# A change to a kernel

A Trainium2 kernel in raw Bass. Each change is traced through the code before it is run; then its result is given, and at the end why.

## The inputs

From the reference program:

~~~python
D_MODEL = 1024
BATCH = 1
SEQ = 256
DEPTH = 1
D_MIX = D_MODEL
D_ATT = D_MIX // 2
ATT_HEAD_DIM = 64
ATT_HEADS = D_ATT // ATT_HEAD_DIM
D_MLSTM = D_MIX - D_ATT
MLSTM_HEADS = 4
MLSTM_HEAD_DIM = D_MLSTM // MLSTM_HEADS
IN_WIDTH = 3 * D_ATT + 4 * D_MLSTM + 2 * MLSTM_HEADS
MOBA_BLOCK = 256
MOBA_TOPK = 3
MOBA_Q_CHUNK = 32
ROPE_THETA = 10000.0
MLSTM_CHUNK = 128
CONV_WIDTH = 4
N_GROUPS = 4
EXPERTS_PER_GROUP = 8
N_EXPERTS = N_GROUPS * EXPERTS_PER_GROUP
TOP_K_EXPERTS = 2
D_EXPERT = 512
MOE_BLOCK_ROWS = 256
NORM_EPS = 1e-6
NEG_INF = -1e30
DEPTH_2 = 2
N_MEM = 256
EPS = 1e-6
SEQ_WIDTH = 2 * D_MODEL
XA_HEADS = 4
XA_HEAD_DIM = D_MODEL // XA_HEADS
XA_WIDTH = XA_HEADS * XA_HEAD_DIM
MIX_WIDTH = SEQ_WIDTH + XA_WIDTH
GLA_HEADS = 4
GLA_DK = (D_MODEL // 2) // GLA_HEADS
GLA_DV = SEQ_WIDTH // GLA_HEADS
GLA_RANK = 16
GLA_TAU = 16.0
GLA_CHUNK = 64
S5_GROUP = 16
S5_GROUPS = SEQ_WIDTH // S5_GROUP
S5_STATE = 64
S5_CHUNK = 128
S5_DT_MIN = 1e-3
S5_DT_MAX = 1e-1
def setup_inputs(seed=0):
    out = dict(first_inputs(seed))
    for name, value in second_inputs(seed + 1).items():
        if name != "x":
            out[name + "_2"] = value
    return out
def setup_inputs(seed=0):
    import zlib
    import numpy as np
    out = dict(_drawn_inputs(seed))
    spreads = {}
    factors = {'norm1_g': 5.428,
     'conv_b': 8.0,
     'attn_out_g': 7.101,
     'mlstm_out_g': 8.0,
     'norm2_g': 3.912,
     'b_rg': 8.0,
     'b_re': 7.808,
     'norm_w_2': 3.109,
     'mem_norm_w_2': 8.0,
     'gla_gate_bias_2': 2.916,
     'gla_out_norm_w_2': 6.811,
     's5_lam_re_2': 200.0,
     's5_b_glu_2': 64.0,
     'final_norm_w_2': 22.489,
     's5_lam_im_2': 25.304,
     's5_log_step_2': 27.68,
     's5_b_re_2': 35.664,
     's5_b_im_2': 35.544,
     's5_c_re_2': 35.08,
     's5_c_im_2': 35.136}
    for name, (base, spread) in spreads.items():
        noise = np.random.default_rng([zlib.crc32(name.encode()), seed]).standard_normal(out[name].shape)
        drawn = base * np.exp(spread * noise) if base else spread * noise
        out[name] = jnp.asarray(drawn.astype(out[name].dtype))
    for name, factor in factors.items():
        out[name] = (out[name] * factor).astype(out[name].dtype)
    return out
~~~

## The kernel

This version passes the check below. Parts that the changes do not touch are left out, as marked.

~~~python
from contextlib import ExitStack
import numpy as np
import concourse.bass as bass
from concourse import mybir
F32 = mybir.dt.float32
F32R = mybir.dt.float32r
BF16 = mybir.dt.bfloat16
I32 = mybir.dt.int32
U32 = mybir.dt.uint32
ALU = mybir.AluOpType
ACT = mybir.ActivationFunctionType
AX = mybir.AxisListType.X
P = 128
TOK = 256
# ... lines 15 to 68 left out
class Core:
    def __init__(self, nc, ctx, dram):
# ... lines 71 to 78 left out
        self.sin = self.sb("sin", [P, TT, 32])
        self.cos = self.sb("cos", [P, TT, 32])
        self.mod = self.sb("mod", [P, 32])
        self.ps = ctx.enter_context(nc.psum_tensor("ps", [P, 8, 512], F32))
        self.stage_sems = None
        self.landed = [self.sem(f"weights_landed_{j}") for j in range(RING)]
        self.tile_done = self.sem("tile_done")
        self.stage_sems = []
    def sb(self, name, shape, dt=F32, ctx=None):
        return (ctx or self.ctx).enter_context(self.nc.sbuf_tensor(name, shape, dt))
    def sem(self, name):
        if self.stage_sems is None:
            return self.ctx.enter_context(self.nc.semaphore(name))
        self.stage_sems.append(self.nc.alloc_semaphore(name))
        return self.stage_sems[-1]
# ... lines 94 to 168 left out
class TwoBanks:
    def __init__(self, k, name, pieces, first=0):
        self.k, self.pieces, self.first = k, [p.split(":") for p in pieces.split()], first
        self.at = {p: i for i, (p, _owner) in enumerate(self.pieces)}
        self.piece_done = k.sem(f"{name}_piece_done")
        self.emptied = {e: k.sem(f"{name}_emptied_{e}") for e in sorted({o for _p, o in self.pieces})}
# ... lines 175 to 190 left out
        return self.piece_done, sum(self.tile(q) is None for q, _o in self.pieces[:self.at[p] + 1])
# ... lines 192 to 196 left out
    w, bank = k.slot(n), banks.bank(p)
# ... lines 198 to 207 left out
def ada_tile(k, banks, pe, m, crep):
# ... lines 209 to 212 left out
    w, bank = k.slot(TILE_OF[p]), banks.bank(p)
    for i in range(2):
        for j in range(4):
            last = pe.matmul(bank[32 * j:32 * j + 32, :], crep[:, 2 * j + i, :], w[:, 2 * j + i, :],
                             start=(i == 0), stop=(i == 1), skip_group_check=True)
# ... lines 218 to 224 left out
        last = pe.matmul(banks.bank(p)[:, f:f + 1], part[:, f * P:(f + 1) * P], k.c("quarters")[:, 0:1],
                         start=True, stop=True)
# ... lines 227 to 233 left out
def stage_mix(k, a):
    nc, d = k.nc, k.dram
    with ExitStack() as ctx:
        sb = lambda n, s, dt=F32: k.sb(n, s, dt, ctx=ctx)
# ... lines 238 to 271 left out
        names = ("small_in", "mix_const_in", "pos_in", "rows_in", "x_in", "mem_in", "w_gate_in", "cexp_ready", "crep_ready",
                 "x_summed", "x_rstd_ready", "x_scaled", "x_turned", "hT_ready",
                 "mem_summed", "mem_rstd_ready", "mem_scaled", "mem_turned", "memT_ready", "angles_ready", "tables_ready",
                 "f_ready", "f_exp", "q4_zeroed", "m_ready", "e_ready", "quads_ready", "rotated", "qk_turned", "qkT_ready",
# ... lines 276 to 279 left out
        (small_in, mix_const_in, pos_in, rows_in, x_in, mem_in, wg_in, cexp_ready, crep_ready, x_summed,
         x_rstd_ready, x_scaled, x_turned, hT_ready, mem_summed, mem_rstd_ready, mem_scaled, mem_turned, memT_ready,
         angles_ready, tables_ready, f_ready, f_exp, q4_zeroed, m_ready, e_ready, quads_ready, rotated, qk_turned, qkT_ready,
# ... lines 283 to 285 left out
         h_by_dve, h_by_act, gain_ready) = (k.sem(n) for n in names)
# ... lines 287 to 294 left out
        with nc.Block() as block:
# ... lines 296 to 334 left out
            def _(pe):
# ... lines 336 to 349 left out
                for kk in range(KD):
                    for g in range(2):
                        last = pe.matmul(banks.bank("GT")[32 * g:32 * g + 4, 0:TOK], w_gate[:, kk, 4 * g:4 * g + 4],
                                         k.hT[:, kk, :], start=(kk == 0), stop=(kk == KD - 1), skip_group_check=True)
# ... lines 354 to 367 left out
                pe.wait_ge(rotated, TT)
# ... lines 369 to 464 left out
                def out_half(i, t, n):
                    k.wait_tile(pe, TILE_OF[f"O{n}"])
                    w = k.slot(TILE_OF[f"O{n}"])
                    for kk in range(4 * i, 4 * i + 4):
                        last = pe.matmul(k.ps[:, 2 * n + t, :], mixT[:, kk, t * P:(t + 1) * P], w[:, kk, :],
                                         start=(kk == 0), stop=(kk == KD - 1), skip_group_check=True)
# ... lines 471 to 502 left out
            def _(act):
# ... lines 504 to 529 left out
                act.activation(k.sin[:], red, ACT.Sin).then_inc(tables_ready, 1)
# ... lines 531 to 624 left out
            def _(dve):
# ... lines 626 to 727 left out
                for t in range(TT):
# ... lines 729 to 731 left out
                    cos, sin = k.cos[:, t, :], k.sin[:, t, :]
                    for g in range(2):
                        dve.tensor_tensor(dst[:, :, g, :], src[:, :, g, :], bc(cos, 1, 16), ALU.mult)
                        dve.tensor_tensor(swp[:, :, g, :], src[:, :, 1 - g, :], bc(sin, 1, 16), ALU.mult)
                    dve.drain()
                    dve.tensor_tensor(dst[:, :, 0, :], dst[:, :, 0, :], swp[:, :, 0, :], ALU.subtract)
                    dve.tensor_tensor(dst[:, :, 1, :], dst[:, :, 1, :], swp[:, :, 1, :], ALU.add).then_inc(rotated, 1)
# ... lines 739 to 886 left out
        last = act.activation(k.hT[:, f, t * P:(t + 1) * P], a["turned_x"](t)[:, f, :], ACT.Identity,
                              bias=k.mod[:, 16 + f:17 + f], scale=k.mod[:, 24 + f:25 + f])
# ... lines 889 to 891 left out
        last = dve.tensor_scalar(k.hT[:, f, t * P:(t + 1) * P], a["turned_x"](t)[:, f, :], k.mod[:, 24 + f:25 + f],
                                 k.mod[:, 16 + f:17 + f], ALU.mult, ALU.add)
# ... lines 894 to 919 left out
        last = dve.tensor_scalar(a["selw"][:, b, t, :], k.c("iota32"), a["rank"][:, t, e], a["comb"][:, t, e],
                                 ALU.is_equal, ALU.mult)
    last.then_inc(a["sel_ready"], 1)
def route_programs(k, a, ctx):
    sb = lambda name, s, dt=F32: k.sb(name, s, dt, ctx=ctx)
# ... lines 925 to 938 left out
    (zeroed, logits_copied, logits_turned, gap_ready, exp_done, chosen_ready, ranked,
     h_turned, h_copied, first_sel_ready) = (k.sem(n) for n in names)
# ... lines 941 to 952 left out
    def tensor(pe):
# ... lines 954 to 977 left out
        for t in range(TT):
            for n in range(2):
                rows = slice(64 * n, 64 * n + 64)
                pe.matmul(k.ps[:, 2 * t + n, :], a["selT"][rows, 1, 0:64].bitcast(BF16), a["y"][rows, :].bitcast(BF16),
                          start=True, stop=False, skip_group_check=True)
# ... lines 983 to 1081 left out
def stage_experts(k, a):
    Q = D // 4
    with ExitStack() as ctx:
        sb = lambda name, s, dt=F32: k.sb(name, s, dt, ctx=ctx)
# ... lines 1086 to 1091 left out
        (done, xg_ready, silu_done, act_ready, act_turned, act_t_ready, turn_begun, selT_done, selT_ready,
         y_ready, part_done, part_taken) = (k.sem(n) for n in names)
# ... lines 1094 to 1113 left out
        with k.nc.Block() as block:
# ... lines 1115 to 1146 left out
            def _(pe):
# ... lines 1148 to 1153 left out
                def scatter(b, t, stop=False):
                    for g in range(4):
                        last = pe.matmul(acc(g, t), selT[group(g), b, t * P:(t + 1) * P], y[group(g), :],
                                         start=False, stop=stop, skip_group_check=True)
# ... lines 1158 to 1298 left out
def stage_first_end(k, a):
    with ExitStack() as ctx:
# ... lines 1301 to 1303 left out
        x_ready, xg_ready, summed, rstd_ready, scaled, turned, half_done, vm_out = (
            k.sem(s) for s in ("moe_added", "x_gained", "end_summed", "end_rstd_ready", "end_scaled", "end_turned",
                               "vm_half_done", "vm_half_out"))
        kept = k.sem("s5_kv_kept")
# ... lines 1308 to 1310 left out
        with k.nc.Block() as block:
# ... lines 1312 to 1339 left out
            def _(act):
                for t in range(TT):
                    for i, (sem, src, junk) in enumerate(((x_ready, k.x, sq), (xg_ready, xg, sq_g))):
                        act.wait_ge(sem, t + 1)
                        act.activation(junk[:, t], src[:, t], ACT.Square, accum_out=ss[:, t, i:i + 1]).then_inc(summed, 1)
                for t in range(TT):
                    act.wait_ge(*((half_done, 1) if t == 0 else (k.tile_done, T_END_FIRST + 1)))
# ... lines 1347 to 1364 left out
            def _(pe):
                k.wait_tile(pe, T_END_FIRST)
                w = k.slot(T_END_FIRST)
                def memory_half(t, kks):
                    for kk in kks:
                        last = pe.matmul(k.ps[:, 6 + t, :], k.memT[:, kk, t * P:(t + 1) * P], w[:, kk, :],
                                         start=(kk == 0), stop=(kk == KD - 1), skip_group_check=True)
                    return last
                memory_half(0, range(KD)).then_inc(half_done, 1)
# ... lines 1374 to 1381 left out
def first_block(k, a):
    with ExitStack() as ctx:
        rows = k.hold_rows(("b_g1", "b_g2"), ctx)
        a |= {
# ... lines 1386 to 1390 left out
            "first_landed": k.sem("first_expert_tile_landed"),
            "expert_landed": [k.sem(f"expert_landed_{r}") for r in range(N_ROOM)],
            "w_router": k.sb("w_router", [P, KD, 36], ctx=ctx), "b_router": k.sb("b_router", [P, 36], ctx=ctx),
            "w_router_in": k.sem("w_router_in"), "b_router_in": k.sem("b_router_in"), "norm_f_in": k.sem("norm_f_in"),
            "sel_ready": k.sem("sel_ready"), "xg_done": k.sem("xg_done"),
            "logits_done": k.sem("logits_done"), "passes_ready": k.sem("passes_ready"),
# ... lines 1397 to 1400 left out
        a["mem_tile"], a["mem_tile_in"] = k.sb("mem_tile", [P, TILE + 32], ctx=ctx), k.sem("mem_tile_in")
# ... lines 1402 to 1411 left out
        a["parts_in"] = [k.sem(f"mem_part_in_{b}") for b in range(2)]
# ... lines 1413 to 1417 left out
class Strassen:
    PLACE = {"p1": (0, 0), "p6": (0, 1), "p5": (1, 0), "p7": (1, 1), "p4": (2, 0), "p3": (3, 0), "p2": (3, 1)}
    PRODUCTS = ("p1", "p6", "p5", "p7", "p4", "p3", "p2")
    def __init__(self, k, name, first, weight_sums, fresh):
        self.k, self.first, self.weight_sums, self.fresh = k, first, weight_sums, fresh
        self.weights_ready = k.sem(f"{name}_weights_ready")
# ... lines 1424 to 1455 left out
class GateTiles(Strassen):
    def __init__(self, k, rows, row_sums, weight_sums, ctx):
        super().__init__(k, "glu", T_GLU, weight_sums, 2)
        self.rows, self.row_sums = rows, row_sums
        self.rows_ready, self.bank_done, self.bank_read, self.gate_summed = (
            k.sem(f"glu_{n}") for n in ("rows_ready", "bank_done", "bank_read", "summed"))
# ... lines 1462 to 1469 left out
    def pe_tile(self, pe, i):
# ... lines 1471 to 1475 left out
        for p in self.PRODUCTS:
# ... lines 1477 to 1480 left out
            for kk in range(4):
                last = pe.matmul(self.sum_of(p), rows[:, kk, :], w[:, kk, :], start=(r == 0 and kk == 0 and h == 0),
                                 stop=(r == 1 and kk == 3), skip_group_check=True)
# ... lines 1484 to 1518 left out
class TokenTiles(Strassen):
    def __init__(self, k, name, first, src, row_sums, weight_sums, quarters, spare):
# ... lines 1521 to 1523 left out
        (self.rows_ready, self.part_done, self.p1_out, self.c11_out, self.u2_out, self.c22_out, self.rest_out) = (
            k.sem(f"{name}_{n}") for n in ("rows_ready", "part_done", "p1_out", "c11_out", "u2_out", "c22_out", "rest_out"))
# ... lines 1526 to 1531 left out
    def pe_products(self, pe, i, bank, products, start):
        factors = self.factors(i, self.rows_of(), self.row_sums)
        for h, p in enumerate(products):
            rows, w = factors[p]
            for kk in range(4):
                last = pe.matmul(self.ps(bank, h), rows[:, kk, :], w[:, kk, :], start=(start and h == 0 and kk == 0),
                                 stop=(kk == 3), skip_group_check=True)
# ... lines 1539 to 1575 left out
class OutProjection(Strassen):
    def __init__(self, k, name, first, zT, bases, row_sums, weight_sums, ctx, fresh=2, sq=None):
# ... lines 1578 to 1580 left out
        self.rows_ready = [k.sem(f"{name}_out_rows_ready_{kb}") for kb in range(3)]
        self.bank_done = k.sem(f"{name}_out_bank_done")
        self.added = k.sem(f"{name}_out_added")
        self.summed = k.sem(f"{name}_out_squared")
# ... lines 1585 to 1588 left out
        self.rstd_ready = k.sem(f"{name}_out_rstd_ready")
# ... lines 1590 to 1602 left out
    def pe_tile(self, pe, i, products=Strassen.PRODUCTS):
# ... lines 1604 to 1609 left out
        for p in products:
            rows, w = factors[p]
            for kk in range(4):
                last = pe.matmul(self.sum_of(n, p), rows[:, kk, :], w[:, kk, :],
                                 start=(first and kk == 0 and self.PLACE[p][1] == 0), stop=(self.ends(i) and kk == 3),
                                 skip_group_check=True)
# ... lines 1616 to 1667 left out
def stage_gla_layer(k, a):
    with ExitStack() as ctx:
        sb = lambda n, s: k.sb(n, s, ctx=ctx)
# ... lines 1671 to 1683 left out
        lr, li, ls, th, red, redc, t1, t2, ar, ai = (sb(f"s5_{x}", [P, 64]) for x in (
# ... lines 1685 to 1691 left out
        c_ready, coef_ready = k.sem("s5_c_ready"), k.sem("s5_coef_ready")
        c_in, c_out = [k.sem(f"s5_c_in_{h}") for h in range(3)], [k.sem(f"s5_c_out_{b}") for b in range(4)]
# ... lines 1694 to 1713 left out
        (low_in, half_done, z_silu, out_dve, out_act, r_done, rT_ready, g_pre, abs_ready, log_ready, g_ready, cum_done, exp_done,
         dec_ready, turned, qkT_ready, att_done, att_ready, upd_done, state_ready, tile_out, o_ready, o_copied, summed,
         rstd_ready, gated, o_turned, z_ready, scored, max_ready, xa_exp_done, p_ready, p_turned, pT_ready,
         xa_out) = (k.sem(n) for n in names)
        lam_in, dt_ready, args_ready, trig_ready, ab_ready, ab_turned, ab_copied, ab_out, s5_scaled, s5_turned = (
            k.sem(x) for x in ("lam_in", "dt_ready", "s5_args_ready", "s5_trig_ready", "s5_ab_ready", "s5_ab_turned",
                               "s5_ab_copied", "s5_ab_out", "s5_norm_scaled", "s5_norm_turned"))
        keys_done, keys_out = k.sem("s5_keys_half_done"), k.sem("s5_keys_out")
# ... lines 1722 to 1734 left out
        def wait_half(engine, i):
            if i % 2:
                engine.wait_ge(k.tile_done, T_GLA + i // 2 + 1)
            else:
                engine.wait_ge(half_done, 1 if i == 0 else 2 + (i - FM) // 2)
# ... lines 1740 to 1743 left out
        with k.nc.Block() as block:
# ... lines 1745 to 1767 left out
            def _(pe):
                def half(i):
# ... lines 1770 to 1786 left out
                    last.then_inc(k.tile_done if h else half_done, 1)
                def intra(t):
                    for h in range(4):
                        last = pe.matmul(lo[:, h, :], att[:, 2 * h + t, :], v[:, t, h * 512:(h + 1) * 512],
                                         start=True, stop=(t == 0), skip_group_check=True)
                    return last
                def inter(t):
                    for h in range(4):
                        last = pe.matmul(lo[:, h, :], qT[:, h, t * P:(t + 1) * P], state[:, h, :],
                                         start=False, stop=True, skip_group_check=True)
# ... lines 1797 to 1930 left out
            def _(act):
# ... lines 1932 to 1991 left out
                for i, (bank, sem, value) in enumerate(((1, keys_done, 1), (4, k.tile_done, T_S5 + 1))):
                    act.wait_ge(sem, value)
# ... lines 1994 to 2113 left out
                    if m % 2:
                        last.then_inc(gated, 1)
                dve.drain()
                dve.wait_ge(trig_ready, 1)
                dve.tensor_tensor(ab[:, 0, :], ar[:], a["decay"][:], ALU.mult)
                dve.tensor_tensor(ab[:, 1, :], ai[:], a["decay"][:], ALU.mult)
                dve.tensor_tensor(t1[:], lr[:], lr[:], ALU.mult)
                dve.tensor_tensor(t2[:], li[:], li[:], ALU.mult)
                dve.drain()
                dve.sem_inc(ab_ready, 1)
                dve.tensor_tensor(a["decay"][:], a["decay"][:], a["decay"][:], ALU.mult)
                dve.tensor_scalar(ar[:], ab[:, 0, :], -1.0, None, ALU.add)
                dve.tensor_tensor(t1[:], t1[:], t2[:], ALU.add)
                dve.drain()
                dve.reciprocal(t1[:], t1[:])
                dve.tensor_tensor(th[:], ar[:], lr[:], ALU.mult)
                dve.tensor_tensor(red[:], ab[:, 1, :], li[:], ALU.mult)
                dve.tensor_tensor(redc[:], ab[:, 1, :], lr[:], ALU.mult)
                dve.tensor_tensor(t2[:], ar[:], li[:], ALU.mult)
                dve.drain()
                dve.tensor_tensor(th[:], th[:], red[:], ALU.add)
                dve.tensor_tensor(redc[:], redc[:], t2[:], ALU.subtract)
                dve.drain()
                pairs = lambda x: x.rearrange("p (q j) -> p q j", j=4)
                coef_re, coef_im = a["coef"][:, 0], a["coef"][:, 1]
                dve.tensor_tensor(coef_re[:, :, 0, :], pairs(th[:]), pairs(t1[:]), ALU.mult)
                dve.tensor_tensor(coef_im[:, :, 0, :], pairs(redc[:]), pairs(t1[:]), ALU.mult)
                dve.drain()
                dve.tensor_tensor(pairs(th[:]), coef_re[:, :, 0, :], pairs(ab[:, 0, :]), ALU.mult)
                dve.tensor_tensor(pairs(t2[:]), coef_im[:, :, 0, :], pairs(ab[:, 1, :]), ALU.mult)
                dve.tensor_tensor(pairs(red[:]), coef_re[:, :, 0, :], pairs(ab[:, 1, :]), ALU.mult)
                dve.tensor_tensor(pairs(redc[:]), coef_im[:, :, 0, :], pairs(ab[:, 0, :]), ALU.mult)
                dve.drain()
                dve.tensor_tensor(coef_re[:, :, 1, :], pairs(th[:]), pairs(t2[:]), ALU.subtract)
                dve.tensor_tensor(coef_im[:, :, 1, :], pairs(red[:]), pairs(redc[:]), ALU.add)
                dve.drain()
                dve.tensor_scalar(a["coef"][:, 2:4], a["coef"][:, 0:2], -1.0, None, ALU.mult).then_inc(coef_ready, 1)
                for r in range(2):
                    dve.wait_ge(o_turned, KD * (r + 1))
                    dve.tensor_copy(zT[:, 8 * r:8 * r + 8, :], fm(lo)).then_inc(z_ready, 1)
                    dve.drain()
                    out.dve_rows(dve, r)
                for i in range(2):
                    out.sum_weights(dve, i)
                dve.wait_ge(scored, 1)
                dve.tensor_reduce(mx[:], s_ps[:], AX, ALU.max)
                dve.drain()
                dve.tensor_scalar(mx[:], mx[:], -1.0 / 16.0, None, ALU.mult).then_inc(max_ready, 1)
                dve.wait_ge(xa_exp_done, 1)
                dve.reciprocal(rs[:], rs[:])
                dve.drain()
                for i in range(8):
                    last = dve.tensor_scalar(p[:, i, :], p[:, i, :], rs[:, i:i + 1], None, ALU.mult)
                last.then_inc(p_ready, 1)
                dve.wait_ge(p_turned, 1)
                dve.tensor_copy(pT, t_ps).then_inc(pT_ready, 1)
                out.sum_weights(dve, 2)
                dve.wait_ge(xa_out, 1)
                z = zT[:, 16:24, :]
                dve.tensor_tensor(z, z, fm(hi), ALU.mult).then_inc(z_ready, 1)
                dve.drain()
                out.dve_rows(dve, 2)
                out.sum_weights(dve, 3)
                out.dve_add(dve, 0)
                out.sum_weights(dve, 4)
                out.sum_weights(dve, 5)
                out.dve_add(dve, 1)
                for j, t in enumerate((1, 0)):
                    dve.wait_ge(out.rstd_ready, j + 1)
                    dve.tensor_scalar(xn[:, t, :], k.x[:, t, :], out.rstd[:, t:t + 1], None, ALU.mult).then_inc(s5_scaled, 1)
                gain = k.col("norm_w_2", 8, KD)
                for j, t in enumerate((1, 0)):
                    for b in range(2):
                        dve.wait_ge(s5_turned, 2 * j + b + 1)
                        dve.tensor_tensor(k.hT[:, 4 * b:4 * b + 4, t * P:(t + 1) * P], hT_ps[:, t, b],
                                          bc(gain[:, 4 * b:4 * b + 4], 2, P), ALU.mult)
def stage_s5_scan(k, a):
    with ExitStack() as ctx:
        sb = lambda name, s: k.sb(name, s, ctx=ctx)
        S = TOK // 2
# ... lines 2194 to 2213 stand in the diff
        starts = [4 + 11 * q // 4 for q in range(17)]
        quarters_of = [list(range(starts[q], starts[q + 1])) for q in range(16)]
        halves_of = [[i // 2 for i in now if i % 2] for now in quarters_of]
        def half_bank(i):
            return k.ps[:, 6 + i % 2, :].rearrange("p (f t) -> p f t", f=2)
        with k.nc.Block() as block:
            @block.sync
            def _(sp):
                def load_b(q):
                    sp.dma_start(b_fm[:, q % 2], k.dram["s5_b"][q]).then_inc(b_in[q % 2], 16)
                    for j in range(4):
                        sp.dma_start(a_fm[32 * j:32 * j + 32, q % 2], k.dram["s5_ab_rows"][:, 4 * q + j, :]
                                     .partition_broadcast(32)).then_inc(b_in[q % 2], 16)
                def load_c(q):
                    sp.dma_start(cb[:, q % 3].rearrange("p c e j g -> p (c e j g)"), k.dram["s5_c_bar"][q]).then_inc(cb_in[q % 3], 16)
                def load_bs(q):
                    sp.dma_start(b_sm[:, q % 2], k.dram["s5_b_by_state"][q]).then_inc(bs_in[q % 2], 16)
                def load_tile(m):
                    sp.wait_ge(k.tile_done, T_S5_SCAN + m - (RING - 1))
                    sp.dma_start(k.ring[:, (T_S5_SCAN + m) % RING, :], k.dram["weights"][T_S5_SCAN + m]
                                 ).then_inc(k.landed[(T_S5_SCAN + m) % RING], 16)
                load_b(0)
                load_c(0)
                load_bs(0)
                sp.dma_start(own[:], k.dram["pair_diag"]).then_inc(own_in, 16)
                load_b(1)
                load_c(1)
                load_bs(1)
                load_tile(RING)
                sp.dma_start(a["kmT"][:, 4:8, :], k.dram["s5_kv"][0:4].rearrange("q p m -> p q m")).then_inc(kv_in, 16)
                for h in range(2):
                    sp.dma_start(a["vm"][:, h, :].rearrange("p (q n) -> p q n", n=P),
                                 k.dram["s5_kv"][4:N_QUARTER, :, h * P:(h + 1) * P].rearrange("q p n -> p q n")).then_inc(kv_in, 16)
                for q in range(N):
                    if q + 2 < N:
                        sp.wait_ge(bu_done, q + 1)
                        load_b(q + 2)
                        if q:
                            sp.wait_ge(y_done, q)
                        load_c(q + 2)
                        sp.wait_ge(skip_done, q + 1)
                        load_bs(q + 2)
                    for i in halves_of[q]:
                        if i % 2:
                            load_tile(i // 2 + RING)
                sp.wait_ge(kv_in, 48)
            @block.tensor
            def _(pe):
                def quarter(j):
                    i, f = j // 2, j % 2
                    m, h = T_S5_SCAN + i // 2, i % 2
                    if f == 0:
                        if h == 0:
                            k.wait_tile(pe, m)
                        if i >= 2:
                            pe.wait_ge(half_out, i - 1)
                    w, out = k.slot(m), half_bank(i)
                    for kk in range(KD):
                        last = pe.matmul(out[:, f, :], w[:, kk, (2 * h + f) * P:(2 * h + f + 1) * P], k.hT[:, kk, :],
                                         start=(kk == 0), stop=(kk == KD - 1))
                    if f:
                        last.then_inc(k.tile_done if h else half_done, 1)
                def bu(q):
# ... lines 2277 to 2284 stand in the diff
                                rows = slice(32 * j, 32 * j + 32)
                                last = pe.matmul(k.ps[:, j, c * S:(c + 1) * S], w[rows, c, :], u_of(q)[rows, e, :],
                                                 start=(e == 0), stop=(e == 1), skip_group_check=True)
                    last.then_inc(bu_done, 1)
# ... lines 2289 to 2306 stand in the diff
                                last = pe.matmul(out[32 * j:32 * j + 32, e * S:(e + 1) * S], cb[:, q % 3, c, 1 - e, j, :],
                                                 x[:, j, e:e + S], start=False, stop=(c == 1), skip_group_check=True)
# ... lines 2309 to 2314 stand in the diff
                    quarter(now[0])
                    if q:
# ... lines 2317 to 2324 stand in the diff
            @block.scalar
            def _(act):
                def angles(q):
                    b = q % 2
                    if q >= 2:
                        act.wait_ge(table_used, q - 1)
                    for j in range(4):
                        turns = a["turns"][:, 4 * q + j:4 * q + j + 1]
                        act.activation(sin[b][:, j, :], even, ACT.Copy, scale=turns, bias=ROUND)
                        act.activation(cos[b][:, j, :], even, ACT.Copy, scale=turns)
                    act.drain()
                    act.activation(sin[b][:], sin[b][:], ACT.Copy, bias=-ROUND).then_inc(angle_ready, 1)
                def tables(q):
                    b = q % 2
                    act.wait_ge(frac_ready, q + 1)
                    act.activation(cos[b][:], sin[b][:], ACT.Abs)
                    act.drain()
                    act.activation(sin[b][:], sin[b][:], ACT.Sin, scale=6.2831845)
                    act.activation(cos[b][:], cos[b][:], ACT.Sin, scale=-6.2831845,
                                   bias=a["half_pi"][:]).then_inc(turn_ready, 1)
                def take(i):
                    act.wait_ge(k.tile_done if i % 2 else half_done, T_S5_SCAN + i // 2 + 1 if i % 2 else i // 2 + 1)
                    d = dsts[i // 2]
                    act.activation(d[:, 2 * (i % 2):2 * (i % 2) + 2, :], half_bank(i), ACT.Copy).then_inc(half_out, 1)
                angles(0)
                tables(0)
                take(0)
                take(1)
                for q in range(N):
                    now = halves_of[q]
                    if q < N - 1:
                        angles(q + 1)
                    for i in now[:1]:
                        take(i)
                    if q < N - 1:
                        tables(q + 1)
                    for i in now[1:]:
                        take(i)
            @block.gpsimd
            def _(pool):
                def fraction(q):
                    b = q % 2
                    pool.wait_ge(angle_ready, q + 1)
                    pool.tensor_tensor(sin[b][:], cos[b][:], sin[b][:], ALU.subtract).then_inc(frac_ready, 1)
                fraction(0)
                for q in range(N):
                    if q >= 2:
                        fraction(q - 1)
                    if q:
                        pool.wait_ge(bu_done, q)
                    pool.wait_ge(b_in[q % 2], 80 * (q // 2 + 1))
                    b = b_fm[:, q % 2]
                    for c in range(2):
                        pool.tensor_tensor(t_ab[:, c], b, bc(a_fm[:, q % 2, c, :], 1, 2), ALU.mult)
                    pool.drain()
                    pool.tensor_tensor(ab[:, 0, :], t_ab[:, 0, 0, :], t_ab[:, 1, 1, :], ALU.subtract)
                    pool.tensor_tensor(ab[:, 1, :], t_ab[:, 0, 1, :], t_ab[:, 1, 0, :], ALU.add).then_inc(ab_ready, 1)
                    pool.drain()
                fraction(N - 1)
            @block.vector
            def _(dve):
                def take_y(q):
                    dve.wait_ge(y_done, q + 1)
                    u, out = (x.rearrange("p e c -> p c e") for x in (
                        u_of(q), k.ps[:, 4 + q % 2, 0:TOK].rearrange("p (e c) -> p e c", e=2)))
                    dve.scalar_tensor_tensor(out=u, in0=u, in1=out, scalar=k.col("s5_d", q),
                                             op0=ALU.mult, op1=ALU.add).then_inc(y_out, 1)
                dve.memset(x_re[:, :, :, 0:1], 0.0)
                dve.memset(x_im[:, :, :, 0:1], 0.0)
                dve.wait_ge(own_in, 16)
                for q in range(N):
                    b = q % 2
                    e_re, e_im = x_re[:, b, :, 1:], x_im[:, b, :, 1:]
                    dve.wait_ge(turn_ready, q + 1)
                    dve.wait_ge(bu_done, q + 1)
# ... lines 2400 to 2406 stand in the diff
                    dve.drain()
                    for j in range(4):
# ... lines 2409 to 2418 stand in the diff
                    dve.tensor_tensor(t_re[:], z_im[:], sin[b][:], ALU.mult)
                    dve.tensor_tensor(t_im[:], z_re[:], sin[b][:], ALU.mult)
                    dve.drain()
# ... lines 2422 to 2427 stand in the diff
    with ExitStack() as ctx:
        sb = lambda name, s: k.sb(name, s, ctx=ctx)
        sig, p, pT = sb("glu_sig", [P, 2, 4, TOK]), sb("xa1_p", [P, 8, TOK]), sb("xa1_pT", [P, 4, 2, TOK])
        mx, rs = sb("xa1_mx", [P, 8]), sb("xa1_rs", [P, 8])
        rows, rows_in = k.hold_rows(("final_norm",), ctx), k.sem("final_row_in")
        names = ("xa1_scored", "xa1_max_ready", "xa1_exp_done", "xa1_p_ready", "xa1_turned", "xa1_pT_ready", "xa1_out_done",
                 "y_gelu", "z_silu", "sig_ready", "z_ready", "xa1_z_ready", "sig_used", "stored", "normed", "gate_turned", "final_gained", "final_normed_act")
        (scored, max_ready, exp_done, p_ready, turned, pT_ready, out_done, y_gelu, z_silu, sig_ready, z_ready,
         xa_z_ready, sig_used, stored, normed, gate_turned, gained, act_normed) = (k.sem(n) for n in names)
        uT, zT = a["uT"], a["zT"]
        pieces = lambda x, n: [x.rearrange("p a n -> p (a n)")[:, i * 4 * n:(i + 1) * 4 * n].rearrange("p (k n) -> p k n", k=4)
                               for i in range(x.shape[1] * x.shape[2] // (4 * n))]
        small = pieces(p[:], P)[:4] + pieces(a["vm"][:], P)[:2] + pieces(a["kmT"][:], P)[:3]
        large = pieces(k.hT[:], TOK) + pieces(k.memT[:], TOK) + pieces(a["xqT"][:], TOK)
        weight_sums = large[0:3], large[3:6]
        out = OutProjection(k, "s5", T_S5_OUT, zT, (0, 4), (small[0:3], small[3:6], small[6:9]), weight_sums, ctx, fresh=0)
        glu_sums = sb("glu_row_sums", [P, 8, 512])
        glu = GateTiles(k, uT, [pieces(glu_sums[:, 4 * r:4 * r + 4, :], P) for r in range(2)], weight_sums, ctx)
        by_gain = sig[:].rearrange("p a f t -> p (a f t)").rearrange("p (t d) -> p t d", t=TT)
        heads = k.ps[:, 4:8, :]
        s_ps = heads.rearrange("p h (t m) -> p (h t) m", t=2)
        t_ps = heads.rearrange("p h (m t) -> p h m t", m=2)
        o_ps = heads.rearrange("p b (f t) -> p (b f) t", f=2)
        gate_ps = lambda n: k.ps[:, 4 + 2 * (n % 2):6 + 2 * (n % 2), :].rearrange("p b (f t) -> p (b f) t", f=2)
        with k.nc.Block() as block:
            @block.sync
            def _(sp):
                sp.dma_start(*rows).then_inc(rows_in, 16)
                stream(k, sp, T_GLU, T_END)
                for j, t in enumerate((1, 0)):
                    sp.wait_ge(act_normed, j + 1)
                    if t == 0:
                        sp.wait_ge(normed, 1)
                    sp.dma_start(out_dram.rearrange("a (t p) d -> p (a t) d", p=P)[:, t, :], by_gain[:, t, :]
                                 ).then_inc(stored, 16)
                sp.wait_ge(stored, 16 * TT)
            @block.tensor
            def _(pe):
                for h in range(4):
                    for t in range(TT):
                        for c in range(2):
                            last = pe.matmul(s_ps[:, 2 * h + t, :], a["xqT"][:, 2 * h + c, t * P:(t + 1) * P],
                                             a["kmT"][:, 2 * h + c, :], start=(c == 0), stop=(c == 1))
                last.then_inc(scored, 1)
                glu.pe_tile(pe, 0)
                glu.pe_tile(pe, 1)
                pe.wait_ge(p_ready, 1)
                for h in range(4):
                    for m in range(2):
                        for t in range(TT):
                            last = pe.transpose(t_ps[:, h, m, t * P:(t + 1) * P], p[:, 2 * h + t, m * P:(m + 1) * P],
                                                k.c("ident"))
                last.then_inc(turned, 1)
                glu.pe_tile(pe, 2)
                glu.pe_tile(pe, 3)
                pe.wait_ge(pT_ready, 1)
                for f in range(8):
                    for m in range(2):
                        last = pe.matmul(o_ps[:, f, :], a["vm"][:, m, f * P:(f + 1) * P], pT[:, f // 2, m, :],
                                         start=(m == 0), stop=(m == 1))
                last.then_inc(out_done, 1)
                glu.pe_tile(pe, 4)
                pe.wait_ge(xa_z_ready, 1)
                for n in range(2):
                    glu.pe_turn(pe, n, gate_ps(n), gate_turned)
                glu.pe_tile(pe, 5)
                glu.pe_tile(pe, 6)
                pe.wait_ge(sig_ready, 1)
                glu.pe_turn(pe, 2, gate_ps(2), gate_turned)
                glu.pe_tile(pe, 7)
                pe.wait_ge(glu.bank_read, 15)
                out.pe_tile(pe, 0, out.PRODUCTS[:5])
                pe.wait_ge(glu.bank_read, 16)
                out.pe_tile(pe, 0, out.PRODUCTS[5:])
                pe.wait_ge(sig_ready, 2)
                glu.pe_turn(pe, 3, gate_ps(3), gate_turned)
                out.pe_tile(pe, 1)
                out.pe_tile(pe, 2)
                pe.wait_ge(sig_ready, 4)
                for i in range(3, 6):
# ... lines 2508 to 2603 left out
def tail(k, mem, out):
    with ExitStack() as ctx:
        a = {"zT": k.sb("zT", [P, 24, TOK], ctx=ctx), **mem}
        for n in ("decay", "turns"):
            a[n] = k.sb(f"s5_{n}", [P, 64], ctx=ctx)
# ... lines 2609 to 2651 left out
def s5_arrays(g):
# ... lines 2653 to 2665 left out
    return {
# ... lines 2667 to 2669 left out
        "pair_diag": (np.arange(P)[:, None] // 32 == np.arange(P)[None, :] // 32).astype(np.float32),
# ... lines 2671 to 2743 left out
~~~

## The check

Each version is built for the chip and then run in the instruction-level simulator with its race detector on. The run must end, and the outputs must be finite and agree with the reference within bounds. A version can fail by a data race, a semaphore race, a deadlock, NaN or inf, wrong values, a read of memory that it has not written, or a refusal by the build. The simulator fills memory that was never written with NaN and refuses most reads of bytes that still belong to an earlier tile.

## Change 1, to the kernel above

~~~diff
--- before.py
+++ after.py
@@ -2194,20 +2194,21 @@
         b_fm, b_sm, a_fm = sb("b_raw", [P, 2, 2, P]), sb("b_by_state", [P, 2, 2, P]), sb("s5_a_rows", [P, 2, 2, P])
         ab, t_ab = sb("ab_bar", [P, 2, P]), sb("ab_tmp", [P, 2, 2, P])
         cb = sb("c_bar", [P, 3, 2, 2, 4, 32])
-        skip, own = sb("skip", [P, P]), sb("pair_diag", [P, P])
+        skip, own = sb("skip", [P, 2, P]), sb("pair_diag", [P, P])
         sin, cos = ([sb(f"s5_{x}{i}", [P, 4, S]) for i in range(2)] for x in ("sin", "cos"))
         z_re, z_im, t_re, t_im = (sb(f"s5_{x}", [P, 4, S]) for x in ("z_re", "z_im", "t_re", "t_im"))
         x_re, x_im = (sb(f"s5_{x}", [P, 2, 4, S + 1]) for x in ("x_re", "x_im"))
         b_in, bs_in = ([k.sem(f"s5_{x}_in_{i}") for i in range(2)] for x in ("b", "b_by_state"))
         cb_in, kv_in = [k.sem(f"s5_c_bar_in_{i}") for i in range(3)], k.sem("s5_kv_in")
         names = ("own_in", "ab_bar_ready", "bu_done", "bu_used", "angle_ready", "frac_ready", "turn_ready",
-                 "table_used", "rotated", "skip_done", "skip_ready", "y_done", "y_out", "first_half_done", "half_out")
+                 "table_used", "rotated", "skip_done", "y_done", "y_out", "first_half_done", "half_out")
         (own_in, ab_ready, bu_done, bu_used, angle_ready, frac_ready, turn_ready, table_used, rotated, skip_done,
-         skip_ready, y_done, y_out, half_done, half_out) = (k.sem(f"s5_{x}") for x in names)
+         y_done, y_out, half_done, half_out) = (k.sem(f"s5_{x}") for x in names)
         N = 16
         even = k.c("iota256").rearrange("p (c e) -> p e c", e=2)[:, 0, :]
         u_of = lambda q: a["uT"][:, q, :].rearrange("p (c e) -> p e c", e=2)
         vr, vi = (k.ps[:, 0:4, c * S:(c + 1) * S] for c in range(2))
+        skip_ps = k.ps[:, 0, 2 * S:3 * S]
         dsts = [a["uT"][:, 4 * m:4 * m + 4, :] for m in range(4)] + [a["zT"][:, 4 * m:4 * m + 4, :] for m in range(6)]
         dsts += [a["xqT"][:, 4 * m:4 * m + 4, :] for m in range(2)]
         n_half = 2 * len(dsts)
@@ -2277,8 +2278,6 @@
                     pe.wait_ge(b_in[q % 2], 80 * (q // 2 + 1))
                     pe.wait_ge(ab_ready, q + 1)
                     pe.wait_ge(half_out, q // 2 + 1)
-                    if q:
-                        pe.wait_ge(bu_used, q)
                     for c in range(2):
                         for e, w in enumerate((ab, b_fm[:, q % 2])):
                             for j in range(4):
@@ -2289,18 +2288,20 @@
                 def skip_product(q):
                     pe.wait_ge(cb_in[q % 3], 16 * (q // 3 + 1))
                     pe.wait_ge(bs_in[q % 2], 16 * (q // 2 + 1))
-                    if q >= 2:
-                        pe.wait_ge(y_out, q - 1)
+                    if q:
+                        pe.wait_ge(bu_used, q)
                     for c in range(2):
-                        last = pe.matmul(k.ps[:, 4 + q % 2, 2 * S:3 * S], b_sm[:, q % 2, c, :],
+                        last = pe.matmul(skip_ps, b_sm[:, q % 2, c, :],
                                          cb[:, q % 3, c, 0].rearrange("p j g -> p (j g)"), start=(c == 0), stop=(c == 1),
                                          skip_group_check=True)
                     last.then_inc(skip_done, 1)
                 def y(q):
-                    pe.wait_ge(skip_ready, q + 1)
+                    pe.wait_ge(bu_used, q + 1)
                     pe.wait_ge(rotated, q + 1)
+                    if q >= 2:
+                        pe.wait_ge(y_out, q - 1)
                     out = k.ps[:, 4 + q % 2, :]
-                    pe.matmul(out[:, 0:S], skip[:], u_of(q)[:, 0, :], start=True, stop=False, skip_group_check=True)
+                    pe.matmul(out[:, 0:S], skip[:, q % 2, :], u_of(q)[:, 0, :], start=True, stop=False, skip_group_check=True)
                     for c, x in enumerate((x_re[:, q % 2], x_im[:, q % 2])):
                         for e in range(2):
                             for j in range(4):
@@ -2309,6 +2310,7 @@
                     last.then_inc(y_done, 1)
                 for j in range(4):
                     quarter(j)
+                skip_product(0)
                 bu(0)
                 for q in range(N):
                     now = quarters_of[q]
@@ -2317,8 +2319,8 @@
                         y(q - 1)
                     quarter(now[1])
                     if q < N - 1:
+                        skip_product(q + 1)
                         bu(q + 1)
-                    skip_product(q)
                     for j in now[2:]:
                         quarter(j)
                 y(N - 1)
@@ -2400,7 +2402,8 @@
                     dve.tensor_tensor(z_re[:], vr, cos[b][:], ALU.mult)
                     dve.tensor_tensor(z_im[:], vi, cos[b][:], ALU.mult)
                     dve.tensor_tensor(t_re[:], vi, sin[b][:], ALU.mult)
-                    dve.tensor_tensor(t_im[:], vr, sin[b][:], ALU.mult).then_inc(bu_used, 1)
+                    dve.tensor_tensor(t_im[:], vr, sin[b][:], ALU.mult)
+                    dve.tensor_tensor(skip[:, b, :], skip_ps, own[:], ALU.mult).then_inc(bu_used, 1)
                     dve.drain()
                     dve.tensor_tensor(z_re[:], z_re[:], t_re[:], ALU.add)
                     dve.tensor_tensor(z_im[:], z_im[:], t_im[:], ALU.subtract)
@@ -2409,10 +2412,6 @@
                         d = a["decay"][:, 4 * q + j:4 * q + j + 1].broadcast_to([P, S])
                         dve.tensor_tensor_scan(z_re[:, j, :], d, z_re[:, j, :], 0.0, ALU.mult, ALU.add)
                         dve.tensor_tensor_scan(z_im[:, j, :], d, z_im[:, j, :], 0.0, ALU.mult, ALU.add)
-                    dve.wait_ge(skip_done, q + 1)
-                    if q:
-                        take_y(q - 1)
-                    dve.tensor_tensor(skip[:], k.ps[:, 4 + b, 2 * S:3 * S], own[:], ALU.mult).then_inc(skip_ready, 1)
                     dve.drain()
                     dve.tensor_tensor(e_re, z_re[:], cos[b][:], ALU.mult)
                     dve.tensor_tensor(e_im, z_im[:], cos[b][:], ALU.mult)
@@ -2422,6 +2421,8 @@
                     dve.sem_inc(table_used, 1)
                     dve.tensor_tensor(e_re, e_re, t_re[:], ALU.subtract)
                     dve.tensor_tensor(e_im, e_im, t_im[:], ALU.add).then_inc(rotated, 1)
+                    if q:
+                        take_y(q - 1)
                     dve.drain()
                 take_y(N - 1)
 def stage_s5_out(k, a, out_dram):
~~~

### Trace

1. The hunks in order.
- Buffers and names: `skip` grows from [P, P] to [P, 2, P]. `skip_ready` leaves both `names` and the unpacking. `skip_ps = k.ps[:, 0, 2 * S:3 * S]` is new, in bank 0.
- `bu`: its `bu_used` wait goes.
- `skip_product`: the `y_out` wait becomes `bu_used >= q`, and its target moves from bank 4+q%2 to bank 0.
- `y`: it waits for `bu_used` q+1 instead of `skip_ready`, gains `y_out >= q - 1`, and reads `skip[:, q % 2, :]`.
- PE order: `skip_product(0)` precedes `bu(0)`, and `skip_product(q + 1)` precedes `bu(q + 1)`.
- DVE: the skip multiply follows the four rotations and carries `bu_used`. The old block with `skip_done`, `take_y` and the multiply goes, and `take_y(q - 1)` moves behind `rotated`.

2. Names and shapes. The new `names` holds own_in, ab_bar_ready, bu_done, bu_used, angle_ready, frac_ready, turn_ready, table_used, rotated, skip_done, y_done, y_out, first_half_done, half_out: 14. The unpacking also has 14 targets. S = 128, so `skip_ps` is columns 256:384 of a 512-column bank. `vr` takes 0:128 and `vi` 128:256 of banks 0 to 3, so no bytes overlap. SBUF grows by 512 bytes per partition; the total cannot be formed from the printed lines.

3. Do the start flags in bank 0 damage the skip product? `skip_product` issues c=0 with start and c=1 without; nothing on PE comes between, so the sum is right. Then `bu` issues c=0, e=0, j=0 with `start=(e == 0)`. The Trainium skill's PSUM page says such a matmul clears bits over the whole bank but not data. The skip sum is already complete and receives no further accumulation, so its data stay. Inside `bu`, the c=1 start clears the bits of the finished c=0 columns in the same way. The pair e=0, e=1 for a given j and c has only matmuls in other banks between its halves. The sums hold.

4. Row tiles in bank 0. `skip_product` contracts 128 rows; `bu` with j=0 contracts rows 0:32 into the same bank. Could they write at once? The full-array matmul occupies row group 0, which j=0 needs too, and the TensorE page gives matmuls that start and complete in program order. Matmuls j=1..3 go to banks 1..3. The two bank-0 writers thus share a row group and follow one another.

5. Does DVE read `skip_ps` after it is written, now that `skip_done` is not awaited there? Iteration q has `dve.wait_ge(bu_done, q + 1)`. That increment sits on the last matmul of `bu(q)`, issued after `skip_product(q)` on PE. In-order completion makes it cover the skip product. For q=0: skip(0), bu(0), bu_done=1. For q=15: both are issued in PE trip 14, bu_done=16. Covered.

6. Does PE overwrite banks 0..3 while DVE reads them? `skip_product(q + 1)` waits `bu_used >= q + 1`, and `bu(q + 1)` stands directly behind it on the same queue. DVE increments `bu_used` on the skip multiply, the fifth and last reader of these banks in iteration q. The DVE queue is strict FIFO, and the increment comes at completion of that last one. No DVE line after it touches banks 0..3. The removed wait in `bu` is therefore replaced by the one just ahead. ACT reads only banks 6 and 7 here, so bank collisions are excluded too.

7. The skip buffer. Iteration q writes `skip[:, b]`; `y(q)` waits `bu_used >= q + 1`, carried by that write. The next write to the slot is in iteration q+2. Has `y(q)` finished by then? `take_y(q)` runs in iteration q+1 and waits `y_done >= q + 1`. Slot 0: written at 0, read by y(0), released by take_y(0) in iteration 1, rewritten at 2. The same wait protects `x_re[:, b]` and `x_im[:, b]`, although `take_y` moved behind the e_re writes: iteration q writes slot b, whose older reader y(q-2) was awaited in iteration q-1.

8. The output banks 4 and 5. `y(q)` starts bank 4+q%2, last read by `take_y(q - 2)`. That is increment number q-1 of `y_out`, precisely the new wait. y(2) waits for 1, y(15) for 14. The skip product no longer touches these banks, so y's start is its first write there.

9. DMA slots. `skip_product(q + 1)` needs load_c(q+1) and load_bs(q+1). Trips 0 and 1 are loaded before the loop, and before `load_tile(RING)`. Later ones come in SP iteration q-1 after bu_done q, y_done q-1 and skip_done q. load_c(q+2) overwrites slot (q-1)%3; y_done q proves y(q-1) finished, and skip(q-1) is older still. load_bs(q+2) overwrites slot q%2 after skip_done q+1. A later increment of `cb_in` or `bs_in` cannot satisfy an earlier PE wait, since each reload waits for the consumer's completion.

10. Deadlock, first trips. PE: quarters 0..3, skip(0), bu(0), bu_done=1. DVE iteration 0 uses turn_ready 1, gives bu_used=1 and rotated=1, with no take_y. PE trip 0: quarters 4 and 5, skip(1) on bu_used 1, bu(1). Pool built ab(1) after bu_done 1. ACT takes half 2 after quarter 5, then tables(1) with fraction(1). DVE iteration 1: bu_used=2, rotated=2, then take_y(0) waits y_done 1. PE trip 1 issues y(0) on rotated 1 and y_done arrives.

11. A middle trip, q=7. PE: y(6) needs bu_used 7, rotated 7 and y_out 5. DVE iteration 6 gives rotated=7 before its take_y(5), and take_y(4) gave y_out 5 in iteration 5. skip(8) needs bu_used 8 from DVE iteration 7, which needs bu_done 8 (PE trip 6), turn_ready 8 (ACT trip 6) and take_y(5), whose y(5) is in PE trip 6. Loads for 8 are in SP iteration 6: bu_done 7, y_done 6, skip_done 7, all in PE trips up to 6. SP tile waits of earlier iterations refer to quarters in those trips. ACT angles(8) wait table_used 7, raised before take_y. Every edge points backwards.

12. The last trip. DVE iteration 15 raises rotated 16, then waits y_done 15 for y(14), in PE trip 15. PE then issues y(15), with y_out 14 available, and the final take_y(15) waits y_done 16. SP stops its refills at q=13. The stage drains.

13. Neighbours on DVE. The skip multiply has one PSUM input, `skip_ps`, and one SBUF input, `own`, already awaited by `own_in`; legal. It shares no bytes with z or t, and `dve.drain()` still separates rotations from their sums. After the scans the drain directly precedes the second rotation. `take_y(q - 1)` touches u and bank 4 or 5, not e_re or e_im. bu(q-1), another reader of that u, is long complete.

14. Weighing: no fault was found. The riskiest new access is `skip_ps` sharing bank 0 with `bu`; it is closed by `pe.wait_ge(bu_used, q)` in `skip_product`, ahead of `bu`, and by `dve.wait_ge(bu_done, q + 1)` on the reading side. The remaining doubt is the unprinted SBUF total. The version is expected to pass.

Verdict before the run: it passes the check (chance of passing: 92 in 100).

### Result

The version passed the check. It also gave the right result on a Trainium2 chip.

## Why change 1 passed

A near version failed with a data race:

~~~text
PsumBankConflict: PSUM bank conflict (core 0): DVE READ(ps) and the earlier PE WRITE(ps) both use PSUM bank 0, partitions 0-31, and nothing orders them: the earlier instruction is PE instruction #3898 and engine DVE is only synchronized with PE instructions through #3896.
Prior Instruction I-6896 :  PE Matmult out=[dt.float32@ps_set+256:[[4096, 128], [1, 128]]] in=[dt.float32@c_bar_set+256:[[1536, 128], [1, 128]], dt.float32@b_by_state_set+128:[[512, 128], [1, 128]]] start_tensor_calc=False stop_tensor_calc=True tile_size=(128, 128) tile_position=(0, 0)  update:S[s5_skip_done]++1
[cut]
~~~

From that version to this one:

~~~diff
--- before.py
+++ after.py
@@ -2279,6 +2279,4 @@
                     pe.wait_ge(ab_ready, q + 1)
                     pe.wait_ge(half_out, q // 2 + 1)
-                    if q:
-                        pe.wait_ge(bu_used, q)
                     for c in range(2):
                         for e, w in enumerate((ab, b_fm[:, q % 2])):
@@ -2291,4 +2289,6 @@
                     pe.wait_ge(cb_in[q % 3], 16 * (q // 3 + 1))
                     pe.wait_ge(bs_in[q % 2], 16 * (q // 2 + 1))
+                    if q:
+                        pe.wait_ge(bu_used, q)
                     for c in range(2):
                         last = pe.matmul(skip_ps, b_sm[:, q % 2, c, :],
@@ -2311,6 +2311,6 @@
                 for j in range(4):
                     quarter(j)
+                skip_product(0)
                 bu(0)
-                skip_product(0)
                 for q in range(N):
                     now = quarters_of[q]
@@ -2320,6 +2320,6 @@
                     quarter(now[1])
                     if q < N - 1:
+                        skip_product(q + 1)
                         bu(q + 1)
-                        skip_product(q + 1)
                     for j in now[2:]:
                         quarter(j)
@@ -2404,5 +2404,4 @@
                     dve.tensor_tensor(t_re[:], vi, sin[b][:], ALU.mult)
                     dve.tensor_tensor(t_im[:], vr, sin[b][:], ALU.mult)
-                    dve.wait_ge(skip_done, q + 1)
                     dve.tensor_tensor(skip[:, b, :], skip_ps, own[:], ALU.mult).then_inc(bu_used, 1)
                     dve.drain()
@@ -2414,4 +2413,5 @@
                         dve.tensor_tensor_scan(z_re[:, j, :], d, z_re[:, j, :], 0.0, ALU.mult, ALU.add)
                         dve.tensor_tensor_scan(z_im[:, j, :], d, z_im[:, j, :], 0.0, ALU.mult, ALU.add)
+                    dve.drain()
                     dve.tensor_tensor(e_re, z_re[:], cos[b][:], ALU.mult)
                     dve.tensor_tensor(e_im, z_im[:], cos[b][:], ALU.mult)
~~~

The easiest place to break is PSUM bank 0. `skip_ps` is in it, and so are the j=0 columns of `vr` and `vi`. DVE starts reading that bank right after `dve.wait_ge(bu_done, q + 1)`, so every PE write of that trip to bank 0 must come before the `bu_done` increment.

`skip_product(q + 1)` now stands ahead of `bu(q + 1)`, and `skip_product(0)` ahead of `bu(0)`. The TensorE page has matmuls complete in program order, so `bu_done` covers both. In the other direction, `pe.wait_ge(bu_used, q)` now opens the PSUM work of the pair. `bu_used` rides on the skip multiply, the last DVE reader of banks 0 to 3.

The near version issued `bu` first. Its `dve.wait_ge(skip_done, q + 1)` stood after the four rotations, so it guarded only the read of `skip_ps`. The rotations could read bank 0 while the skip product wrote it. The message fits: the earlier write is the Matmult updating `s5_skip_done`, #3898, while DVE is synchronized through #3896, likely the last matmul of `bu`. The offsets +256 and +128 give c=1 in slot 0 of both buffers, likely q=0. The DVE instruction is not named; likely a rotation.

The deciding rule, one bank and quadrant touched by two unordered engines, comes from the message and agrees with the PSUM page. Disjoint columns do not help.

The trace in hindsight. The forecast was right. Step 5 decided it: `bu_done` sits on the last matmul of `bu(q)`, behind `skip_product(q)`. Step 6 closed the opposite direction, and step 14 named the same bank as the riskiest place. Step 5 asks only about the read of `skip_ps`; the near version shows that the rotations' reads of bank 0 need the same order, which the same line gives. Recounted: 14 names and 14 targets, 512 bytes of growth, `y(15)` waiting for 14, refills ending at q=13. The result settles the doubt about the SBUF total, left open in steps 2 and 14 because it rests on unprinted lines, and the chip run also gave the right result.

To carry over. When a matmul result moves into a PSUM bank that another engine already reads, check that its writes are ordered before or after every read of any column of that bank and quadrant, not only the read of the new columns.
